# A change to a kernel

A Trainium2 kernel in Tile. Each change is traced through the code before it is run; then its result is given, and at the end why.

## The inputs

From the reference program:

~~~python
D_MODEL = 1024
BATCH = 1
SEQ = 2048
DEPTH = 1
DEC_BATCH = 8
DEC_SEQ = 16
PAST_LEN = 256
CHUNK = 64
MIX_WIDTH = D_MODEL
HG_WIDTH = MIX_WIDTH // 2
HG_HEAD_DIM = 128
HG_HEADS = HG_WIDTH // HG_HEAD_DIM
ATT_WIDTH = MIX_WIDTH - HG_WIDTH
ATT_HEAD_DIM = 64
ATT_HEADS = ATT_WIDTH // ATT_HEAD_DIM
LEFT_CHUNKS = 8
ATT_REACH = LEFT_CHUNKS * CHUNK
BAND = ATT_REACH + CHUNK
REL_CLIP = 128
N_REL = 2 * REL_CLIP + 1
D_FF = 4 * D_MODEL
IN_WIDTH = 4 * HG_WIDTH + 3 * ATT_WIDTH
SPLITS = [HG_WIDTH, 2 * HG_WIDTH, 3 * HG_WIDTH, 4 * HG_WIDTH,
          4 * HG_WIDTH + ATT_WIDTH, 4 * HG_WIDTH + 2 * ATT_WIDTH]
EPS = 1e-6
NEG = -1e30
kernel_name = 'hymba_hgrn2_chunkband_stream_step'
_drawn_inputs = setup_inputs
def setup_inputs(seed: int = 0) -> dict:
    key = jax.random.key(seed)
    ks = jax.random.split(key, 16)
    n = lambda k, shape, s: (jax.random.normal(k, shape, jnp.float32) * s)
    att_cache_len = min(ATT_REACH, PAST_LEN)
    return {
        'x_prompt': n(ks[0], (BATCH, SEQ, D_MODEL), 1.0),
        'x_sample': n(ks[1], (DEC_BATCH, DEC_SEQ, D_MODEL), 1.0),
        'state_hgrn': n(ks[2], (DEPTH, DEC_BATCH, HG_HEADS, HG_HEAD_DIM, HG_HEAD_DIM), 0.5),
        'cache_k': n(ks[3], (DEPTH, DEC_BATCH, att_cache_len, ATT_HEADS, ATT_HEAD_DIM), 1.0),
        'cache_v': n(ks[4], (DEPTH, DEC_BATCH, att_cache_len, ATT_HEADS, ATT_HEAD_DIM), 1.0),
        'lb_param': n(ks[5], (DEPTH, HG_WIDTH), 0.5),
        'norm1_g': 1.0 + n(ks[6], (DEPTH, D_MODEL), 0.1),
        'w_in': n(ks[7], (DEPTH, D_MODEL, IN_WIDTH), D_MODEL ** -0.5),
        'hg_norm_g': 1.0 + n(ks[8], (DEPTH, HG_WIDTH), 0.1),
        'rel_bias': n(ks[9], (DEPTH, ATT_HEADS, N_REL), 0.5),
        'att_norm_g': 1.0 + n(ks[10], (DEPTH, ATT_WIDTH), 0.1),
        'w_out': n(ks[11], (DEPTH, MIX_WIDTH, D_MODEL), MIX_WIDTH ** -0.5),
        'norm2_g': 1.0 + n(ks[12], (DEPTH, D_MODEL), 0.1),
        'w_up': n(ks[13], (DEPTH, D_MODEL, D_FF), D_MODEL ** -0.5),
        'w_down': n(ks[14], (DEPTH, D_FF, D_MODEL), 0.5 * D_FF ** -0.5),
        'final_norm_g': 1.0 + n(ks[15], (D_MODEL,), 0.1),
    }
def setup_inputs(seed=0):
    import zlib
    import numpy as np
    out = dict(_drawn_inputs(seed))
    spreads = {}
    factors = {}
    for name, (base, spread) in spreads.items():
        noise = np.random.default_rng([zlib.crc32(name.encode()), seed]).standard_normal(out[name].shape)
        drawn = base * np.exp(spread * noise) if base else spread * noise
        out[name] = __import__('jax').numpy.asarray(drawn.astype(out[name].dtype))
    for name, factor in factors.items():
        out[name] = (out[name] * factor).astype(out[name].dtype)
    return out
~~~

## The kernel

This version passes the check below. Parts that the changes do not touch are left out, as marked.

~~~python
from contextlib import ExitStack
import concourse.bass as bass
import concourse.tile as tile
from concourse import mybir
from concourse.masks import make_identity
from concourse._compat import with_exitstack
F32 = mybir.dt.float32
F32R = mybir.dt.float32r
BF16 = mybir.dt.bfloat16
U8 = mybir.dt.uint8
AF = mybir.ActivationFunctionType
ALU = mybir.AluOpType
PSUM = bass.MemoryType.PSUM
DRAM = bass.MemoryType.DRAM
P = 128
D = 1024
KT = D // P
NPT = 16
NTT = 17
HGH = 4
AH = 8
DFF = 4096
EPS = 1e-6
# ... lines 24 to 30 stand in the diff
TODO.append(("o", range(12, 14)))
NV = 10
HN = KT * P * max(len(x) for x in GROUPS_M)
def splits(n):
    k = -(-n // 512)
    s = n // k
    return [(i * s, s) for i in range(k)]
LAG1, LAG = 18.0, 36.0
class Ctx:
    pass
def consts(c, pool):
    nc = c.nc
    c.ident = pool.tile([P, P], F32, name="ident")
    make_identity(nc, c.ident)
    c.ones = pool.tile([P, P], F32, name="ones")
    nc.gpsimd.memset(c.ones, 1.0)
    c.r1 = pool.tile([P, NTT], F32, name="r1")
# ... lines 48 to 50 left out
def gain_tile(c, pool, name, a):
    n = a.shape[-1]
    t = pool.tile([P, n], F32, name=name)
    c.nc.sync.dma_start(out=t, in_=a.broadcast_to([P, n]))
    return t
def gain_rows(c, t, a, ps_pool, tag):
# ... lines 57 to 59 left out
    def spread():
        for o in range(0, n, 512):
            ps = ps_pool.tile([P, 512], F32, tag=tag, name="grow_ps")
            nc.tensor.matmul(ps, c.ones[0:1, :], t[0:1, o:o + 512], start=True, stop=True)
            nc.scalar.copy(t[:, o:o + 512], ps)
    return spread
def rsq(c, ss, n, width, key="", r=None):
    nc = c.nc
    if r is None:
        r = c.small.tile([P, 8], F32, tag="r" + key, name="r", bufs=4)
    nc.gpsimd.tensor_scalar(out=r[:, :n], in0=ss, scalar1=1.0 / width, scalar2=EPS,
                            op0=ALU.mult, op1=ALU.add)
    nc.gpsimd.tensor_tensor(out=r[:, :n], in0=r[:, :n], in1=c.mhalf[:, :n], op=ALU.pow)
    return r
def sumsq(c, x, n, key=""):
    nc = c.nc
    junk = c.junk.tile([P, n], BF16, tag="junk" + key.replace("y", ""), name="junk")
    ss = c.small.tile([P, 1], F32, tag="ss" + key, name="ss", bufs=4)
    nc.scalar.activation(junk[:, :n], x, AF.Square, accum_out=ss)
    return ss
def rows(c, prompt, sample, t):
    return prompt[t * P:(t + 1) * P, :] if t < NPT else sample
def transpose_split(c, src, hi, lo, col, nk=KT):
    nc = c.nc
    for k0 in range(0, nk, 4):
        ps = c.ps_tx.tile([P, 4, P], F32, tag=c.ps_tx_tag, name="tx")
        for k in range(4):
            nc.tensor.transpose(ps[:, k, :], src[:, (k0 + k) * P:(k0 + k + 1) * P], c.ident)
        h = hi[:, k0:k0 + 4, col:col + P]
        nc.scalar.copy(h, ps)
        nc.vector.tensor_tensor(out=lo[:, k0:k0 + 4, col:col + P], in0=ps, in1=h.bitcast(F32),
                                op=ALU.subtract)
def norm_rows(c, x, g, out, key=""):
    r = rsq(c, sumsq(c, x, D, key), 1, D, key)
    c.nc.vector.scalar_tensor_tensor(out=out, in0=x, scalar=r[:, 0:1], in1=g,
                                     op0=ALU.mult, op1=ALU.mult)
def weave(a, na, b, nb):
    done = [0.0, 0.0]
    live = [True, True]
    turn = None
    idle = 0
    while any(live):
        i = turn if turn is not None else int(done[0] * nb > done[1] * na)
        turn = None
        if not live[i]:
            i = 1 - i
        try:
            w = next((a, b)[i])
        except StopIteration:
            live[i] = False
            continue
        if w is None:
            turn = 1 - i
            idle += 1
            if idle > 1 or not live[1 - i]:
                yield None
                idle = 0
        else:
            done[i] += w
            idle = 0
            yield w
def run(gen):
    for w in gen:
        assert w is not None
class HT:
    def __init__(self, c, tiles):
        self.c, self.tiles, self.next, self.ld = c, tiles, 0, []
        self.hi, self.lo = c.hT
    def ready(self):
        return True
    def pre(self, n=1):
        while n and len(self.ld) < len(self.tiles) and self.ready():
            self.ld.append(self.load(self.tiles[len(self.ld)]))
            n -= 1
    def add(self):
        j = self.next
        if j == len(self.tiles) or not self.ready():
            return
        self.next += 1
        self.pre(j + 1 - len(self.ld))
        self.put(self.ld[j], slice(j * P, (j + 1) * P))
        self.pre()
    def load(self, t):
        c, nc = self.c, self.c.nc
        first = t not in c.r1_known
        if first:
            token_scale(c, t, c.xfirst[t])
        xT = c.xin.tile([P, D], F32, tag="x", name="xT")
        nc.sync.dma_start(out=xT, in_=c.xT[t])
        xT = xT.rearrange("p (k t) -> p k t", k=KT)
        eng = nc.vector if first and t != NPT else nc.gpsimd
        eng.tensor_tensor(out=xT, in0=xT, in1=c.g1[:, :, None].broadcast_to([P, KT, P]), op=ALU.mult)
        rb = c.small.tile([P, P], F32, tag="rb", name="rb", bufs=3)
        nc.scalar.activation(rb, c.ones, AF.Copy, scale=c.r1[:, t:t + 1])
        return xT, rb
    def put(self, x, col):
        c, nc = self.c, self.c.nc
        xT, rb = x
        ps = c.ps_tx.tile([P, 4, P], F32, tag=c.ps_tx_tag, name="rT")[:, 0, :]
        nc.tensor.matmul(ps, rb, c.ident, start=True, stop=True)
        nc.vector.tensor_tensor(out=xT, in0=xT, in1=ps[:, None, :].broadcast_to([P, KT, P]), op=ALU.mult)
        h = self.hi[:, :, col]
        nc.scalar.copy(h, xT)
        nc.vector.tensor_tensor(out=self.lo[:, :, col], in0=xT, in1=h.bitcast(F32), op=ALU.subtract)
def token_scale(c, t, x):
    c.r1_known.add(t)
    rsq(c, sumsq(c, x, D), 1, D, r=c.r1[:, t:t + 1])
def token_scales(c, tiles):
    x = None
    for t in list(tiles) + [None]:
        if x is not None:
            token_scale(c, last, x)
        if t is not None:
            last, x = t, c.xst.tile([P, D], F32, tag="x", name="x")
            c.nc.scalar.dma_start(out=x, in_=rows(c, c.x_prompt, c.x_sample, t))
        yield
class OT(HT):
    def __init__(self, c, tiles, ready=lambda: True):
        super().__init__(c, tiles)
        self.ready = ready
    def load(self, t):
        c = self.c
        og = c.xin.tile([P, D], F32, tag="x", name="og")
        c.nc.sync.dma_start(out=og, in_=c.og[t * P:(t + 1) * P, :])
        return og
    def put(self, og, col):
        transpose_split(self.c, og, self.hi, self.lo, col.start)
def wpools(c, s, bufs, raws, xs):
    c.xin = s.enter_context(c.tc.tile_pool(reuse_waits="tile", name="xin", bufs=xs))
# ... lines 189 to 195 stand in the diff
        self.p = []
        self.kp = kp = PIECE // ncol
        for r0 in range(0, w.shape[1], RAW):
# ... lines 199 to 229 stand in the diff
    for i, (lh, ll, rh, rl) in enumerate(pairs):
        nc.tensor.matmul(ps, lh, rh, start=(i == 0), stop=False)
        nc.tensor.matmul(ps, lh, rl, start=False, stop=False)
        nc.tensor.matmul(ps, ll, rh, start=False, stop=(i == n - 1))
        if (i + 1) % (n // parts) == 0 and i + 1 < n:
            yield
PARTS = 2
Y1, Y2 = 1.7, 1.7
def proj_fm(c, w, hT, n, parts=PARTS):
    hi, lo = hT.hi, hT.lo
    for f in range(WC // P):
        fs = slice(f * P, (f + 1) * P)
        for c0, cn in splits(n):
            ps = c.ps_mm.tile([P, 512], F32, tag="mm", name="mm")[:, :cn]
            cs = slice(c0, c0 + cn)
            for _ in mm3(c, ps, [(w.hi(k, fs), w.lo(k, fs), hi[:, k, cs], lo[:, k, cs]) for k in range(KT)], parts):
                yield f, cs, None
            yield f, cs, ps
def proj_tm(c, w, hT, js, parts=PARTS):
    hi, lo = hT.hi, hT.lo
    full = slice(0, WC)
    for j in js:
        ts = slice(j * P, (j + 1) * P)
        ps = c.ps_mm.tile([P, 512], F32, tag="mm", name="mm")[:, :WC]
        for _ in mm3(c, ps, [(hi[:, k, ts], lo[:, k, ts], w.hi(k, full), w.lo(k, full)) for k in range(KT)], parts):
            yield j, None
        yield j, ps
def fm_cost(cs):
    return 0.01 * (cs.stop - cs.start) / PARTS
TM_COST = 2.6 / PARTS
def lower_bound(c, pool):
# ... lines 261 to 265 left out
    row = c.small.tile([P, P], F32, tag="rb", name="rb", bufs=3)[0:4, :]
    nc.sync.dma_start(out=row, in_=c.lb_param.rearrange("o (h p) -> (o h) p", p=P))
    ps = c.ps_tx.tile([P, 4, P], F32, tag=c.ps_tx_tag, name="lbT")[:, 0, :4]
    nc.tensor.transpose(ps, row, c.ident[0:4, 0:4])
# ... lines 270 to 272 left out
    nc.vector.tensor_tensor(out=a, in0=a, in1=mx, op=ALU.subtract)
    nc.scalar.activation(e, a, AF.Exp)
    nc.vector.reciprocal(a, e)
    nc.vector.tensor_tensor(out=e, in0=e, in1=a, op=ALU.mult)
    nc.vector.tensor_tensor(out=c.lb, in0=e, in1=e, op=ALU.subtract)
    nc.vector.tensor_scalar(out=c.lb1, in0=c.lb, scalar1=-1.0, scalar2=1.0, op0=ALU.mult, op1=ALU.add)
def hgrn_proj(c, gs, start):
    nc = c.nc
    hT = start
    GMAX = max(len(x) for x in GROUPS) * P
    flat = c.qf
    b = c.h0p.tile([P, HN], F32, tag="h_lo", name="bias")
    c.bias = b[:, :AH * 640].rearrange("p (h k) -> p h k", h=AH)
    c.oa = b[:, AH * 640:AH * 640 + D]
    for gi, g in enumerate(gs):
        tiles = GROUPS[gi]
        n = len(tiles) * P
        nxt = None
        g.v = [c.hv.tile([P, 512], F32, tag="v", name="v") for _ in tiles]
        def tok(w, dst, ch, sig, done, pre=None):
            for j in range(len(tiles)):
                if pre:
                    pre()
                for _, ps in proj_tm(c, w, hT, [j]):
                    if ps is None:
                        yield TM_COST
                        continue
                    d = dst[j][:, ch * WC:(ch + 1) * WC]
                    if sig:
                        sg = c.sig.tile([P, 512], F32, tag="sig", name="sig")[:, :WC]
                        nc.scalar.activation(sg, ps, AF.Sigmoid)
                        nc.gpsimd.tensor_tensor(out=sg, in0=sg, in1=c.hgain[:, ch * WC:(ch + 1) * WC], op=ALU.mult)
                        nc.vector.tensor_tensor(out=d, in0=ps, in1=sg, op=ALU.mult)
                    else:
                        nc.scalar.copy(d, ps)
                    yield TM_COST
                done.append(j)
        w = next(c.ws)
        yield from tok(w, g.v, 0, False, [], pre=hT.add)
        scales = token_scales(c, GROUPS[gi + 1] if gi + 1 < len(gs) else [])
        o = 4 * GMAX * (gi % 2)
        g.q, g.f = (flat[:, x:x + HGH * GMAX].rearrange("p (h n) -> p h n", h=HGH)[:, :, :n]
                    for x in (2 * o, 2 * o + HGH * GMAX))
        for ch in range(2):
            w = next(c.ws)
            for f, cs, ps in proj_fm(c, w, hT, n):
                if ps is None:
                    yield fm_cost(cs)
                    continue
                h = ch * 2 + f
                sg = c.sig.tile([P, 512], F32, tag="sig", name="sig")[:, :cs.stop - cs.start]
                nc.scalar.activation(sg, ps, AF.Sigmoid)
                nc.vector.tensor_scalar(out=g.f[:, h, cs], in0=sg, scalar1=c.lb1[:, h:h + 1],
                                        scalar2=c.lb[:, h:h + 1], op0=ALU.mult, op1=ALU.add)
                next(scales, None)
                yield fm_cost(cs)
        if 1 <= gi <= 4:
            att_bias(c, 2 * gi - 2, 2)
        for ch in range(2):
            w = next(c.ws)
            for f, cs, ps in proj_fm(c, w, hT, n):
                if ps is None:
                    yield fm_cost(cs)
                    continue
                nc.scalar.copy(g.q[:, ch * 2 + f, cs], ps)
                next(scales, None)
                yield fm_cost(cs)
        g.fq = True
        if not gi:
            c.hgain_put()
        w = next(c.ws)
        yield from tok(w, g.v, 1, False, [])
        g.gate = [c.hv.tile([P, 512], F32, tag="gate", name="gate") for _ in tiles]
        for ch in range(2):
            w = next(c.ws)
            if ch:
                nxt = HT(c, GROUPS[(gi + 1) % len(gs)])
            fin = []
            for cost in tok(w, g.gate, ch, True, fin):
                if nxt and len(fin) > nxt.next:
                    nxt.add()
# ... lines 354 to 356 left out
        hT = nxt
    yield from att_v(c, c.vt, GROUPS[0], hT)
    c.hT0 = hT
def hgrn_tile(c, g, j, t, seq):
    nc = c.nc
    sample = t == NPT
    ts = slice(j * P, (j + 1) * P)
    q, f = g.q[:, :, ts], g.f[:, :, ts]
    top = 16 if sample else P
# ... lines 366 to 369 left out
    nc.vector.tensor_tensor(out=qp, in0=q, in1=f, op=ALU.mult)
    nc.scalar.activation(ks, f, AF.Copy, bias=1.0, scale=-1.0)
    ps = c.ps_sc.tile([P, HGH, P], F32, tag=f"sc{seq % 2}", name="ps_sc")
    for h in range(HGH):
        nc.tensor.matmul(ps[:, h, :], ks[:, h, :], q[:, h, :], start=True, stop=True)
    nc.vector.tensor_tensor(out=sc, in0=ps, in1=c.ident[:, None, :].broadcast_to([P, HGH, P]), op=ALU.mult)
    tcur, B, off, lev = f, 1, 0, 0
    while B < top:
        n2 = P // (2 * B)
        ps = c.ps_sc.tile([P, HGH, P], F32, tag=f"sc{seq % 2}", name="ps_sc")
# ... lines 380 to 386 left out
        else:
            pc = ps.rearrange("p h t -> p (h t)")[:, :HGH * 64].rearrange("p (m b) -> p m b", b=B)
            up = qp.rearrange("p h (n two b) -> p h n two b", two=2, b=B)[:, :, :, 1, :]
# ... lines 390 to 414 left out
    ps = c.ps_st.tile([P, HGH, P], F32, tag="st", name="ps_kt")
# ... lines 416 to 419 left out
    po = c.ps_o.tile([P, HGH, P], F32, tag="o", name="ps_o")
    vv = v.rearrange("p (h d) -> p h d", h=HGH)
    if not sample:
        first = t == 0
# ... lines 424 to 427 left out
        pst = c.ps_st.tile([P, HGH, P], F32, tag="st", name="ps_st")
# ... lines 429 to 454 left out
                pst = c.ps_st.tile([P, HGH, P], F32, tag="st", name="ps_st")
# ... lines 456 to 475 left out
def phase_hgrn(c):
    tc, nc = c.tc, c.nc
    with ExitStack() as s:
        def pool(name, bufs, **k):
            return s.enter_context(tc.tile_pool(reuse_waits="tile", name=name, bufs=bufs, **k))
        cp = pool("h_const", 1)
# ... lines 482 to 487 left out
        c.ps_mm = pool("h_psmm", 2, space=PSUM)
        c.ps_tx, c.ps_tx_tag = pool("h_pstr", 2, space=PSUM), "tx"
# ... lines 490 to 516 left out
        gs = [Ctx() for _ in GROUPS]
# ... lines 518 to 559 left out
def att_group(c, g, tiles):
    nc = c.nc
    tiles = [t for t in tiles if t < NPT]
    oT = c.ob.tile([P, 3, 4, P], F32, tag="oT", name="oT", bufs=1)
    rs = [c.small.tile([P, AH], F32, tag=f"rsum{j}", name="rs") for j in range(len(tiles))]
    for ft in range(4):
        while g.nk <= ft or (ft >= 2 and not g.nv):
            yield None
        poT = c.ps_po.tile([P, 4, P], F32, tag="po", name="ps_oT")
        q, ql = g.q[ft]
        for j, i in enumerate(tiles):
            nk = min(i, 4) + 1
            Wn = nk * P
            k0 = 512 + j * P + P - Wn
# ... lines 574 to 576 left out
            st = []
# ... lines 578 to 619 left out
        ps = c.ps_po.tile([P, 4, P], F32, tag="po", name="tr")
# ... lines 621 to 631 left out
def att_sample(c, qbd, kraw, vs):
# ... lines 633 to 638 left out
    for b in range(8):
# ... lines 640 to 644 left out
        S = c.ps_smp.tile([P, 512], F32, tag="sp", name="S")
# ... lines 646 to 662 left out
        ps = c.ps_smp.tile([P, 4, P], F32, tag="sp", name="tr")
# ... lines 664 to 668 left out
        po = c.ps_smp.tile([P, 4, P], F32, tag="sp", name="ps_os")[:, :, :32]
# ... lines 670 to 677 left out
    for ft in range(4):
        po = c.ps_smp.tile([P, 8, 32], F32, tag="sp", name="ps_on")
# ... lines 680 to 684 left out
    ps = c.ps_smp.tile([P, 4, P], F32, tag="sp", name="tr")
# ... lines 686 to 690 left out
def att_proj(c, gs):
    todo = TODO
    fin = {t: gs[g] for g, ts in enumerate(GROUPS) for t in ts}
    def src(i):
        if i == len(todo):
            return None
        kind, g = todo[i]
        return HT(c, GROUPS[g]) if kind == "p" else OT(c, g, lambda: all(fin[t].fin for t in g))
    hT, vt = c.hT0, c.vt
    for i, (kind, g) in enumerate(todo):
        nxt = src(i + 1)
        last = i == len(todo) - 1
# ... lines 703 to 707 left out
def out_group(c, oT, nxt, pool=None):
    nc = c.nc
    for ch in range(D // WC):
        w = W(c, c.w_out[ch], pool=pool) if pool else next(c.ws)
        cs = slice(ch * WC, (ch + 1) * WC)
# ... lines 713 to 725 left out
    for _, ps in proj_tm(c, w, oT, [j]):
# ... lines 727 to 738 left out
        for _, ps in proj_tm(c, w, hT, [j]):
# ... lines 740 to 742 left out
def att_proj_group(c, gs, gi, vt, hT, nxt):
    nc = c.nc
    GMAX = max(len(x) for x in GROUPS) * P
    g = gs[gi]
    tiles = GROUPS[gi]
# ... lines 748 to 754 left out
    if gi:
        yield from att_v(c, vt, tiles, hT)
    for ch in range(2):
        w = next(c.ws)
        for f, cs, ps in proj_fm(c, w, hT, n):
            if ps is None:
                yield fm_cost(cs)
                continue
            ft = ch * 2 + f
            q = c.qp_.tile([P, GMAX], F32R, tag="qd", name="qd")
            ql = c.qp_.tile([P, GMAX], F32R, tag="ql", name="ql")
            g.q[ft] = (q, ql)
            nc.scalar.activation(q[:, :npr], ps[:, :npr], AF.Copy, scale=-0.125)
            nc.vector.scalar_tensor_tensor(out=ql[:, :npr], in0=ps[:, :npr], scalar=-0.125,
                                           in1=q.bitcast(F32)[:, :npr], op0=ALU.mult, op1=ALU.subtract)
            if sample:
                qs = c.krp.tile([P, P], F32, tag="qs", name="qs", bufs=1)
                nc.scalar.activation(qs, ps[:, npr:npr + P], AF.Copy, scale=-0.125)
                nc.gpsimd.dma_start(out=c.sq[ft], in_=qs)
            yield fm_cost(cs)
    for ch in range(2):
        w = next(c.ws)
        for f, cs, ps in proj_fm(c, w, hT, n):
            if ps is None:
                yield fm_cost(cs)
                continue
            ft = ch * 2 + f
            raw = c.krp.tile([P, GMAX], F32, tag="kraw", name="kraw")[:, :n]
            nc.scalar.copy(raw, ps)
            yield fm_cost(cs)
            while prv and prv.done <= ft:
# ... lines 786 to 791 left out
            kc = slice(512, 512 + npr)
            nc.scalar.copy(K[:, 0, kc], raw[:, :npr])
            nc.vector.tensor_tensor(out=K[:, 1, kc], in0=raw[:, :npr], in1=K.bitcast(F32)[:, 0, kc],
                                    op=ALU.subtract)
            fs = slice(ft * P, (ft + 1) * P)
            js = [j for j, t in enumerate(tiles) if NPT - 4 <= t < NPT]
            if js:
                t0 = (tiles[js[0]] - 12) * P
                nc.sync.dma_start(out=c.o_kp[fs, t0:t0 + len(js) * P], in_=raw[:, js[0] * P:(js[-1] + 1) * P])
            if sample:
                nc.sync.dma_start(out=c.o_ks[fs, :], in_=raw[:, npr:npr + P])
                nc.gpsimd.dma_start(out=c.sk[ft], in_=raw[:, npr:npr + P])
            g.nk = ft + 1
    w = next(c.ws)
    for j, t in enumerate(tiles):
        for _, ps in proj_tm(c, w, hT, [j]):
            if ps is not None:
                nc.scalar.copy(vt[t][:, WC:2 * WC], ps)
# ... lines 810 to 814 left out
        if j and nxt:
            nxt.add()
            yield 1.0
    g.nv = True
def phase_att(c):
    tc, nc = c.tc, c.nc
    GMAX = max(len(x) for x in GROUPS) * P
    with ExitStack() as s:
        def pool(name, bufs, **k):
            return s.enter_context(tc.tile_pool(reuse_waits="tile", name=name, bufs=bufs, **k))
        cp = pool("a_const", 1)
# ... lines 826 to 830 left out
        c.sp = pool("a_s", 2)
        c.yo = pool("a_yo", 3)
        c.ps_mm = pool("a_psmm", 3, space=PSUM)
        c.ps_po = pool("a_pspo", 1, space=PSUM)
        c.ps_tx, c.ps_tx_tag = c.ps_mm, "mm"
        c.ps_s = pool("a_pss", 2, space=PSUM)
        kw = 2 * (512 + GMAX)
        flat = c.h0p.tile([P, HN], F32R, tag="h_hi", name="K012")
        c.K = [flat[:, i * kw:(i + 1) * kw] for i in range(3)] + [cp.tile([P, kw], F32R, tag="K3", name="K3")]
        c.K = [x.rearrange("p (e n) -> p e n", e=2) for x in c.K]
        c.again = gain_tile(c, cp, "again", c.att_g)
        c.late = lambda: cp.tile([P, kw], F32, tag="K3", name="g2")[:, :D]
        gs = [Ctx() for _ in GROUPS]
        for g in gs:
            g.nk, g.nv, g.done, g.q, g.fin = 0, False, 0, [None] * 4, False
        def att():
            yield LAG
            for g, tiles in zip(gs, GROUPS):
                yield from att_group(c, g, tiles)
        run(weave(att_proj(c, gs), 19.5, att(), 13.5))
def h_tiles(pool, g):
    g.hi, g.lo = (pool.tile([P, HN], F32R, tag=x, name=x).rearrange("p (k n) -> p k n", k=KT)
                  for x in ("h_hi", "h_lo"))
def prepare(c, tiles, g, ready=None, g2=None):
    if ready:
        while not ready():
            yield None
        g2 = g2()
        h_tiles(c.h0p, g)
        c.nc.sync.dma_start(out=g2, in_=c.norm2_g.broadcast_to([P, D]))
    else:
        g2 = c.g2
    for j, t in enumerate(tiles):
        x2 = c.xin.tile([P, D], F32, tag="x", name="x2")
        c.nc.sync.dma_start(out=x2, in_=c.x1[t * P:(t + 1) * P, :])
        norm_rows(c, x2, g2, x2)
        transpose_split(c, x2, g.hi, g.lo, j * P)
        yield 1.0
def sample_mixer(c):
    tc, nc = c.tc, c.nc
    with ExitStack() as s:
        c.smp = s.enter_context(tc.tile_pool(reuse_waits="tile", name="s_smp", bufs=1))
        c.again = gain_tile(c, c.smp, "again", c.att_g)
        qbd = c.smp.tile([P, 4, 8, 32], F32, name="qbd")
        qs = c.smp.tile([P, 4, P], F32, name="qs")
        ksam = c.smp.tile([P, 4, P], F32, name="ksam")
        vsam = c.smp.tile([P, 512], F32, name="vsam")
        nc.gpsimd.memset(qbd, 0.0)
        nc.sync.dma_start(out=qs, in_=c.sq.rearrange("f p t -> p f t"))
        nc.sync.dma_start(out=ksam, in_=c.sk.rearrange("f p t -> p f t"))
        nc.sync.dma_start(out=vsam, in_=c.sv)
        for e in range(2):
            src = slice(64 * e, 64 * e + 64)
            nc.gpsimd.tensor_copy(qbd[src, :, :, 16 * e:16 * e + 16],
                                  qs[src].rearrange("p f (b t) -> p f b t", b=8))
        yield from att_sample(c, qbd, ksam, vsam)
    with ExitStack() as s:
        op = s.enter_context(tc.tile_pool(reuse_waits="tile", name="s_oT", bufs=1))
        c.yo = s.enter_context(tc.tile_pool(name="s_yo", bufs=3))
        wp = s.enter_context(tc.tile_pool(name="s_w", bufs=4))
        o = OT(c, [14, 15, NPT])
        o.hi, o.lo = (op.tile([P, KT, 3 * P], F32R, name="sT_" + x) for x in ("hi", "lo"))
        o.pre(2)
# ... lines 894 to 970 stand in the diff
                 x_T, m_lev, m_row,
                 y_p, y_s, o_sp, o_kp, o_vp, o_ss, o_ks, o_vs, phases=7, dbg=None):
    c = Ctx()
    c.tc, c.nc = tc, tc.nc
    c.x_prompt, c.x_sample, c.state_in = x_prompt, x_sample, state_hgrn
    c.cache_k, c.cache_v, c.lb_param, c.w_in = cache_k, cache_v, lb_param, w_in
    c.hg_g, c.bias_p, c.bias_s, c.att_g, c.w_out = hg_norm_g, bias_p, bias_s, att_norm_g, w_out
    c.norm2_g, c.w_up, c.w_down, c.final_g, c.xT = norm2_g, w_up, w_down, final_norm_g, x_T
    c.m_lev, c.m_row = m_lev, m_row
    c.y_p, c.y_s, c.o_sp, c.o_kp, c.o_vp, c.o_ss, c.o_ks, c.o_vs = y_p, y_s, o_sp, o_kp, o_vp, o_ss, o_ks, o_vs
    def pool(name, bufs, **k):
        return ctx.enter_context(tc.tile_pool(reuse_waits="tile", name=name, bufs=bufs, **k))
    const = pool("const", 1)
    dram = pool("dram", 1, space=DRAM)
    c.small = pool("small", 2)
    consts(c, const)
    c.og = dram.tile([NTT * P, D], F32, name="og") if dbg is None else dbg
# ... lines 988 to 999 stand in the diff
        hTp = s.enter_context(tc.tile_pool(reuse_waits="tile", name="hT", bufs=1))
        n = max(len(x) for x in GROUPS) * P
        c.hT = [hTp.tile([P, KT, n], F32R, name="hT_" + x) for x in ("hi", "lo")]
        if phases & 1:
            phase_hgrn(c)
        if phases & 2:
            phase_att(c)
    if phases & 4:
        phase_mlp(c)
_OUTS = [(2048, 1024), (128, 1024), (4, 128, 128), (512, 512), (512, 512),
         (8, 4, 128, 128), (512, 128), (128, 512)]
def _layout(inp):
    import numpy as np
    f = lambda a, *s: np.ascontiguousarray(np.asarray(a)).reshape(*s)
    rb = f(inp["rel_bias"], 8, 257)
    e = np.ascontiguousarray(np.concatenate([np.repeat(rb[:, :1], 511, axis=1), rb[:, :256]], axis=1))
    cut = lambda a, n: f(f(a, 8, 128, n, 256).transpose(2, 1, 0, 3), n, 128, 2048)
# ... lines 1017 to 1021 left out
    return [
# ... lines 1023 to 1029 left out
        ("w_in", cut(inp["w_in"], 14)),
# ... lines 1031 to 1034 left out
        ("w_out", cut(inp["w_out"], 4)),
        ("norm2_g", f(inp["norm2_g"], 1, 1024)),
        ("w_up", cut(inp["w_up"], 16)),
        ("w_down", f(f(inp["w_down"], 16, 2, 128, 2, 512).transpose(0, 3, 2, 1, 4), 16, 2, 128, 1024)),
# ... lines 1039 to 1043 left out
def kernel(**inputs):
    import numpy as np
    import concourse.bacc as bacc
    from concourse.bass_utils import run_bass_kernel_spmd
    nc = bacc.Bacc("TRN2", target_bir_lowering=False, num_devices=1)
    arrays, args = {}, []
    for name, a in _layout(inputs):
        arrays["in_" + name] = a
        args.append(nc.dram_tensor("in_" + name, a.shape, mybir.dt.from_np(a.dtype), kind="ExternalInput").ap())
    for i, shape in enumerate(_OUTS):
        args.append(nc.dram_tensor(f"out_{i}", shape, F32, kind="ExternalOutput").ap())
# ... lines 1055 to 1057 left out
    y_p, y_s, sp, kp, vp, ss, ks, vs = (r[f"out_{i}"] for i in range(len(_OUTS)))
    return (y_p.reshape(1, 2048, 1024), y_s.reshape(8, 16, 1024), sp.reshape(1, 1, 4, 128, 128),
            kp.T.reshape(1, 1, 512, 8, 64), vp.reshape(1, 1, 512, 8, 64), ss.reshape(1, 8, 4, 128, 128),
            ks.T.reshape(1, 8, 16, 8, 64), vs.reshape(1, 8, 16, 8, 64))
~~~

## The check

Each version is built for the chip and then run in the instruction-level simulator with its race detector on. The run must end, and the outputs must be finite and agree with the reference within bounds. A version can fail by a data race, a semaphore race, a deadlock, NaN or inf, wrong values, a read of memory that it has not written, or a refusal by the build. The simulator fills memory that was never written with NaN and refuses most reads of bytes that still belong to an earlier tile. Tile gives a tile its slot at its first write; tiles of one tag take their slots in the order in which the code first writes them, while other ready work may be reordered; a deadlock over slots is found when the kernel is built. The race detector takes semaphore waits and drains, with what follows from them, as order. Queue order serves between TensorE's matmuls and transposes, except in the row-tile case below; on another engine it does not order a compute instruction's write after an earlier compute instruction's read, whatever the distance. It also counts as data races, when nothing orders them, two engines on one PSUM bank and 32-partition quadrant, reads included; two matmuls from different row tiles of one tiling mode into one bank and quadrant; and two Pool instructions in which different Q7 cores both read or both write the same 16 partitions, the cores being counted from each operand's start partition. A wait on an engine's compute instruction covers its earlier compute instructions. Most reads of SBUF or PSUM bytes last written under another tensor's name are refused, padding included.

## Change 1, to the kernel above

~~~diff
--- before.py
+++ after.py
@@ -24,7 +24,7 @@
 BIG = 1e30
 WC = 256
 GROUPS = [[0, 1, 16], [2, 3, 4], [5, 6, 7], [8, 9, 10], [11, 12, 13], [14, 15]]
-GROUPS_M = [list(range(0, 6)), list(range(6, 12)), list(range(12, 17))]
+GROUPS_M = [list(range(0, 5)), list(range(5, 11)), list(range(11, 17))]
 TODO = [("p", 0), ("p", 1)]
 for _g in range(2, len(GROUPS)):
     TODO += [("p", _g), ("o", range(3 * _g - 6, 3 * _g - 3))]
@@ -189,7 +189,7 @@
     c.junk = s.enter_context(c.tc.tile_pool(reuse_waits="tile", name="junk", bufs=1))
     c.wraw = s.enter_context(c.tc.tile_pool(reuse_waits="tile", name="wraw", bufs=raws))
     c.wsp = s.enter_context(c.tc.tile_pool(reuse_waits="tile", name="wsp", bufs=bufs))
-RAW, PIECE = 1024, 512
+RAW, PIECE, NPIECE = 1024, 512, 8
 class W:
     def __init__(self, c, w, ncol=WC, pool=None):
         nc = c.nc
@@ -199,31 +199,80 @@
             raw = c.wraw.tile([P, RAW], F32, tag="wraw", name="wraw")
             nc.sync.dma_start(out=raw, in_=w[:, r0:r0 + RAW])
             for o in range(0, RAW, PIECE):
-                rw = raw[:, o:o + PIECE]
-                hi = (pool or c.wsp).tile([P, PIECE], F32R, tag="whi", name="whi")
-                lo = (pool or c.wsp).tile([P, PIECE], F32R, tag="wlo", name="wlo")
-                nc.scalar.copy(hi, rw)
-                nc.vector.tensor_tensor(out=lo, in0=rw, in1=hi.bitcast(F32), op=ALU.subtract)
-                self.p.append(tuple(x.rearrange("p (k c) -> p k c", k=kp) for x in (hi, lo)))
+                self.p.append(tuple(x.rearrange("p (k c) -> p k c", k=kp)
+                                    for x in wsplit(c, raw[:, o:o + PIECE], pool)))
     def hi(self, k, s):
         return self.p[k // self.kp][0][:, k % self.kp, s]
     def lo(self, k, s):
         return self.p[k // self.kp][1][:, k % self.kp, s]
+class Down:
+    def __init__(self, c, i):
+        self.c = c
+        self.b = []
+        for a in range(2):
+            for b in range(2):
+                raw = c.wq.tile([P, 1024], F32, tag=f"b{a}{b}", name="wq")
+                c.nc.sync.dma_start(out=raw, in_=c.w_down[2 * i + a, b])
+                self.b.append(raw)
+    def sub(self, out, x, y):
+        self.c.nc.gpsimd.tensor_tensor(out=self.b[out], in0=self.b[x], in1=self.b[y], op=ALU.subtract)
+    def parts(self, i):
+        if i == 2:
+            self.sub(0, 1, 0)
+        elif i == 3:
+            self.sub(0, 3, 0)
+            self.sub(2, 0, 2)
+        elif i == 4:
+            self.sub(1, 3, 1)
+        return WS(self.c, self.b[(0, 2, 0, 2, 1, 0, 3)[i]])
+def wsplit(c, rw, pool=None):
+    nc = c.nc
+    hi = (pool or c.wsp).tile([P, PIECE], F32R, tag="whi", name="whi")
+    lo = (pool or c.wsp).tile([P, PIECE], F32R, tag="wlo", name="wlo")
+    nc.scalar.copy(hi, rw)
+    nc.vector.tensor_tensor(out=lo, in0=rw, in1=hi.bitcast(F32), op=ALU.subtract)
+    return hi, lo
+class WS(W):
+    def __init__(self, c, raw):
+        self.kp = 1
+        self.p = [tuple(x.rearrange("p (k c) -> p k c", k=1) for x in wsplit(c, raw[:, o:o + PIECE]))
+                  for o in range(0, 1024, PIECE)]
 def wseq(c):
-    srcs = [(c.w_in[i], WC) for _ in GROUPS for i in (4, 2, 3, 0, 1, 5, 6, 7)]
+    def one(*a):
+        return 4, lambda: W(c, *a)
+    def two(fc):
+        return 4, lambda: [W(c, c.w_down[fc, 0], 512), W(c, c.w_down[fc, 1], 512)]
+    srcs = [one(c.w_in[i]) for _ in GROUPS for i in (4, 2, 3, 0, 1, 5, 6, 7)]
     for kind, _ in TODO:
-        srcs += [(c.w_in[i], WC) for i in (12, 8, 9, 10, 11, 13)] if kind == "p" else \
-            [(c.w_out[i], WC) for i in range(D // WC)]
-    for _ in GROUPS_M:
-        for fc in range(DFF // WC):
-            srcs += [(c.w_up[fc], WC), (c.w_down[fc, 0], 512), (c.w_down[fc, 1], 512)]
-    w = W(c, *srcs[0])
+        srcs += [one(c.w_in[i]) for i in (12, 8, 9, 10, 11, 13)] if kind == "p" else \
+            [one(c.w_out[i]) for i in range(D // WC)]
+    for gi in range(len(GROUPS_M)):
+        for i in range(DFF // 512):
+            if not gi or (gi == len(GROUPS_M) - 1 and i == DFF // 512 - 1):
+                for fc in (2 * i, 2 * i + 1):
+                    srcs += [one(c.w_up[fc]), two(fc)]
+            else:
+                d = {}
+                def first(i=i, d=d):
+                    d[0] = Down(c, i)
+                    return d[0].parts(0)
+                srcs += [one(c.w_up[2 * i]), one(c.w_up[2 * i + 1]), (2, first)]
+                srcs += [(2, lambda x=x, d=d: d[0].parts(x)) for x in range(1, 7)]
+    ahead, used, at = [], 0, 0
+    def fill(cur):
+        nonlocal at, used
+        while at < len(srcs) and cur + used + srcs[at][0] <= NPIECE:
+            ahead.append((srcs[at][0], srcs[at][1]()))
+            used += srcs[at][0]
+            at += 1
+    ahead.append((srcs[0][0], srcs[0][1]()))
+    used, at = srcs[0][0], 1
     yield None
-    for x in srcs[1:]:
-        nxt = W(c, *x)
+    while ahead:
+        n, w = ahead.pop(0)
+        used -= n
+        fill(n)
         yield w
-        w = nxt
-    yield w
 def mm3(c, ps, pairs, parts=1):
     nc = c.nc
     n = len(pairs)
@@ -894,77 +943,216 @@
         yield 1.0
         for w in out_group(c, o, None, wp):
             yield 0.12 * w
+def prepare_away(c, pool, tiles, hd):
+    nc = c.nc
+    hd = [x.rearrange("p (k n) -> p k n", k=KT) for x in hd]
+    for j, t in enumerate(tiles):
+        x2 = c.xin.tile([P, D], F32, tag="x", name="x2")
+        nc.sync.dma_start(out=x2, in_=c.x1[t * P:(t + 1) * P, :])
+        norm_rows(c, x2, c.g2, x2)
+        for k0 in range(0, KT, 4):
+            ps = c.ps_tx.tile([P, 4, P], F32, tag=c.ps_tx_tag, name="tx")
+            for k in range(4):
+                nc.tensor.transpose(ps[:, k, :], x2[:, (k0 + k) * P:(k0 + k + 1) * P], c.ident)
+            hi = pool.tile([P, 4, P], F32R, tag="sthi", name="sthi")
+            lo = pool.tile([P, 4, P], F32R, tag="stlo", name="stlo")
+            nc.scalar.copy(hi, ps)
+            nc.vector.tensor_tensor(out=lo, in0=ps, in1=hi.bitcast(F32), op=ALU.subtract)
+            for d, x in zip(hd, (hi, lo)):
+                nc.sync.dma_start(out=d[:, k0:k0 + 4, j * P:(j + 1) * P], in_=x.bitcast(F32))
+        yield 1.0
+def fetch(c, g, hd):
+    h_tiles(c.h0p, g)
+    for k in range(KT):
+        for d, x in zip(hd, (g.hi, g.lo)):
+            c.nc.sync.dma_start(out=x.bitcast(F32)[:, k, :], in_=d.rearrange("p (k n) -> p k n", k=KT)[:, k, :])
 def phase_mlp(c):
     tc, nc = c.tc, c.nc
     GMAX = max(len(g) for g in GROUPS_M) * P
-    FC = WC
-    with ExitStack() as s:
-        def pool(name, bufs, **k):
-            return s.enter_context(tc.tile_pool(reuse_waits="tile", name=name, bufs=bufs, **k))
-        cp = pool("m_const", 1)
-        yp = pool("m_y", 7)
-        up = pool("m_u", 1)
-        wp = pool("m_u2", 2)
-        c.ps_mm = pool("m_psmm", 4, space=PSUM)
-        c.ps_tx, c.ps_tx_tag = pool("m_pstx", 2, space=PSUM), "tx"
-        c.ps_smp = pool("m_pssmp", 2, space=PSUM)
-        c.g2 = gain_tile(c, cp, "g2", c.norm2_g)
-        gf = gain_tile(c, cp, "gf", c.final_g)
-        pend = []
-        def finish(t, y):
-            norm_rows(c, y, gf, y, "y")
-            nc.sync.dma_start(out=rows(c, c.y_p, c.y_s, t), in_=y)
-        def mlp(tiles, g):
-            n = len(tiles) * P
+    HALF = GMAX // 2
+    full = slice(0, 512)
+    top = ExitStack()
+    base = top.enter_context(ExitStack())
+    def pool(s, name, bufs, **k):
+        return s.enter_context(tc.tile_pool(reuse_waits="tile", name=name, bufs=bufs, **k))
+    cp = pool(base, "m_const", 1)
+    c.ps_mm = pool(base, "m_psmm", 4, space=PSUM)
+    c.ps_tx, c.ps_tx_tag = pool(base, "m_pstx", 2, space=PSUM), "tx"
+    c.ps_smp = pool(base, "m_pssmp", 2, space=PSUM)
+    c.g2 = gain_tile(c, cp, "g2", c.norm2_g)
+    gf = gain_tile(c, cp, "gf", c.final_g)
+    pend = []
+    def finish(t, y):
+        norm_rows(c, y, gf, y, "y")
+        nc.sync.dma_start(out=rows(c, c.y_p, c.y_s, t), in_=y)
+    def up(wu, g, n, dst, use=None):
+        for f, cs, ps in proj_fm(c, wu, g, n, 1):
+            u = dst(f, cs)
+            nc.scalar.activation(u, ps, AF.Relu)
+            nc.vector.scalar_tensor_tensor(out=u, in0=ps, scalar=0.0, in1=u, op0=ALU.max, op1=ALU.mult)
+            if use:
+                use(f, cs, u)
+            for x in pend[:2]:
+                finish(*x)
+            del pend[:2]
+    def plain(g, tiles, ys, dst, usplit, at, then=None):
+        n = len(tiles) * P
+        up(next(c.ws), g, n, dst, usplit)
+        if then:
+            then()
+        wd = next(c.ws)
+        for j, y in enumerate(ys()):
+            for dc, w in enumerate(wd):
+                ps = c.ps_mm.tile([P, 512], F32, tag="mm", name="mm")
+                list(mm3(c, ps, [at(k, j) + (w.hi(k, full), w.lo(k, full)) for k in range(2)]))
+                ysl = y[:, dc * 512:(dc + 1) * 512]
+                nc.vector.tensor_tensor(out=ysl, in0=ps, in1=ysl, op=ALU.add)
+            yield j
+    def group0(g, tiles, nxt):
+        with ExitStack() as s:
+            pu = pool(s, "m_u", 1)
+            pu2 = pool(s, "m_u2", 2)
+            py = pool(s, "m_y", len(tiles))
+            st = {}
             ys = []
-            for fc in range(DFF // FC):
-                wu = next(c.ws)
-                uh = up.tile([P, FC // P, GMAX], F32R, tag="uh", name="uh")
-                ul = up.tile([P, FC // P, GMAX], F32R, tag="ul", name="ul")
-                for f, cs, ps in proj_fm(c, wu, g, n, 1):
-                    cn = cs.stop - cs.start
-                    u2 = wp.tile([P, 384], F32, tag="u2", name="u2")[:, :cn]
-                    nc.scalar.activation(u2, ps, AF.Relu)
-                    nc.vector.scalar_tensor_tensor(out=u2, in0=ps, scalar=0.0, in1=u2,
-                                                   op0=ALU.max, op1=ALU.mult)
-                    nc.scalar.copy(uh[:, f, cs], u2)
-                    nc.vector.tensor_tensor(out=ul[:, f, cs], in0=u2, in1=uh.bitcast(F32)[:, f, cs],
-                                            op=ALU.subtract)
-                    for x in pend[:2]:
-                        finish(*x)
-                    del pend[:2]
-                if not fc:
+            def dst(f, cs):
+                if not f and not cs.start:
+                    st["h"], st["l"] = (pu.tile([P, 2, GMAX], F32R, tag=x, name=x) for x in ("uh", "ul"))
+                return pu2.tile([P, 384], F32, tag="u2", name="u2")[:, :cs.stop - cs.start]
+            def usplit(f, cs, u):
+                h = st["h"][:, f, cs]
+                nc.scalar.copy(h, u)
+                nc.vector.tensor_tensor(out=st["l"][:, f, cs], in0=u, in1=h.bitcast(F32), op=ALU.subtract)
+            def at(k, j):
+                ts = slice(j * P, (j + 1) * P)
+                return st["h"][:, k, ts], st["l"][:, k, ts]
+            def get():
+                if not ys:
                     for t in tiles:
-                        y = yp.tile([P, D], F32, tag="y", name="y")
+                        y = py.tile([P, D], F32, tag="y", name="y")
                         nc.sync.dma_start(out=y, in_=c.x1[t * P:(t + 1) * P, :])
                         ys.append(y)
-                wd = [next(c.ws), next(c.ws)]
-                full = slice(0, 512)
-                for j, y in enumerate(ys):
-                    ts = slice(j * P, (j + 1) * P)
-                    for dc, w in enumerate(wd):
-                        ps = c.ps_mm.tile([P, 512], F32, tag="mm", name="mm")
-                        list(mm3(c, ps, [(uh[:, k, ts], ul[:, k, ts], w.hi(k, full), w.lo(k, full))
-                                         for k in range(FC // P)]))
-                        ysl = y[:, dc * 512:(dc + 1) * 512]
-                        nc.vector.tensor_tensor(out=ysl, in0=ps, in1=ysl, op=ALU.add)
-                    if fc == DFF // FC - 1:
-                        if g.last and pend:
-                            finish(*pend.pop())
-                        pend.append((tiles[j], y))
+                return ys
+            NF = DFF // WC
+            for fc in range(NF):
+                for j in plain(g, tiles, get, dst, usplit, at, nxt if fc == NF - 1 else None):
+                    if fc == NF - 1:
+                        pend.append((tiles[j], ys[j]))
                 yield 1.0
-            if g.last:
+    def wino(gs):
+        with ExitStack() as s:
+            pa = pool(s, "m_a", 1)
+            po = pool(s, "m_op", 3)
+            c.wq = pool(s, "m_wq", 1)
+            sp = pool(s, "m_st", 1)
+            pe = pool(s, "m_acc", 1)
+            yield sp
+            NF = DFF // 512
+            for g, tiles, nxt in gs:
+                last = g is gs[-1][0]
+                e0, e1, e2 = ([pe.tile([P, 1024], F32, tag=f"e{i}{j}", name=f"e{i}") for j in range(3)] for i in range(3))
+                e3 = [pe.tile([P, 512], F32, tag=f"e3{j}", name="e3") for j in range(3)]
+                L, R = slice(0, 512), slice(512, 1024)
+                acc = [[x[:, y] for x in e] for e, y in
+                       ((e0, L), (e2, L), (e1, R), (e3, L), (e2, R), (e1, L), (e0, R))]
+                def usplit(u):
+                    h = po.tile([P, 2, HALF], F32R, tag="uh", name="uh")
+                    l = po.tile([P, 2, HALF], F32R, tag="ul", name="ul")
+                    nc.scalar.copy(h, u)
+                    nc.vector.tensor_tensor(out=l, in0=u, in1=h.bitcast(F32), op=ALU.subtract)
+                    return h, l
+                def step(i):
+                    a = [[pa.tile([P, 2, HALF], F32, tag=f"a{t}{k}", name="a") for k in range(2)] for t in range(2)]
+                    ops = []
+                    def use(f, cs, u):
+                        if f and not cs.start:
+                            ops.append(usplit(a[0][kh]))
+                    for kh in range(2):
+                        up(next(c.ws), g, GMAX, lambda f, cs: a[cs.start // HALF][kh][:, f, :], use)
+                    if i == NF - 1 and nxt:
+                        nxt()
+                    def comb(out, p, q, op):
+                        nc.gpsimd.tensor_tensor(out=out, in0=p, in1=q, op=op)
+                    comb(a[0][0], a[0][0], a[1][0], ALU.subtract)
+                    comb(a[1][0], a[1][0], a[1][1], ALU.add)
+                    ops.append(usplit(a[1][0]))
+                    def after(p):
+                        if p == 0:
+                            ops.append(usplit(a[1][1]))
+                        elif p == 1:
+                            ops.append(usplit(a[0][0]))
+                            comb(a[1][1], a[1][1], a[0][0], ALU.subtract)
+                        elif p == 2:
+                            ops.append(usplit(a[1][1]))
+                            comb(a[0][1], a[0][1], a[1][1], ALU.subtract)
+                        elif p == 3:
+                            ops.append(usplit(a[0][1]))
+                    for p in range(7):
+                        w = next(c.ws)
+                        h, l = ops[p]
+                        for j in range(3):
+                            ts = slice(j * P, (j + 1) * P)
+                            ps = c.ps_mm.tile([P, 512], F32, tag="mm", name="mm")
+                            list(mm3(c, ps, [(h[:, k, ts], l[:, k, ts], w.hi(k, full), w.lo(k, full))
+                                             for k in range(2)]))
+                            if i:
+                                nc.vector.tensor_tensor(out=acc[p][j], in0=ps, in1=acc[p][j], op=ALU.add)
+                            else:
+                                nc.scalar.copy(acc[p][j], ps)
+                        after(p)
+                def collect():
+                    ys = [None] * 6
+                    for j in range(3):
+                        x1 = []
+                        for t in (tiles[j], tiles[j + 3]):
+                            x1.append(c.xin.tile([P, D], F32, tag="x", name="xr"))
+                            nc.sync.dma_start(out=x1[-1], in_=c.x1[t * P:(t + 1) * P, :])
+                        p1, p2, p5, p4, p7, p6, p3 = (acc[p][j] for p in range(7))
+                        for o, q in ((p6, p1), (p5, p6), (p1, p2), (p3, p5)):
+                            nc.gpsimd.tensor_tensor(out=o, in0=o, in1=q, op=ALU.add)
+                        v = e1[j].rearrange("p (a b) -> p a b", a=2)
+                        nc.gpsimd.tensor_tensor(out=v, in0=v, in1=p7[:, None, :].broadcast_to([P, 2, 512]), op=ALU.add)
+                        nc.gpsimd.tensor_tensor(out=p6, in0=p6, in1=p4, op=ALU.subtract)
+                        for k, y in enumerate((e0[j], e1[j])):
+                            nc.vector.tensor_tensor(out=y, in0=y, in1=x1[k], op=ALU.add)
+                            ys[j + 3 * k] = y
+                    return ys
+                for i in range(NF - last):
+                    step(i)
+                    yield 2.0
+                ys = collect()
+                if not last:
+                    pend.extend(zip(tiles, ys))
+                    continue
+                st = {}
+                def dst(f, cs):
+                    return a0[cs.start // HALF][:, f, :]
+                def use(f, cs, u):
+                    if f:
+                        st[cs.start // HALF] = usplit(a0[cs.start // HALF])
+                def at(k, j):
+                    h, l = st[j // 3]
+                    ts = slice((j % 3) * P, (j % 3 + 1) * P)
+                    return h[:, k, ts], l[:, k, ts]
+                for fc in range(2):
+                    a0 = [pa.tile([P, 2, HALF], F32, tag=f"a{t}0", name="a") for t in range(2)]
+                    for j in plain(g, tiles, lambda: ys, dst, use, at):
+                        if fc:
+                            if pend:
+                                finish(*pend.pop())
+                            pend.append((tiles[j], ys[j]))
+                    yield 1.0
                 finish(*pend.pop())
-        h1 = Ctx()
-        c.h0.last = h1.last = False
-        def side():
-            yield from sample_mixer(c)
-            h_tiles(pool("m_h", 1), h1)
-            yield from prepare(c, GROUPS_M[1], h1)
-        run(weave(mlp(GROUPS_M[0], c.h0), 17.0, side(), 26.0))
-        run(weave(mlp(GROUPS_M[1], h1), 17.0, prepare(c, GROUPS_M[2], c.h0), 5.0))
-        c.h0.last = True
-        run(mlp(GROUPS_M[2], c.h0))
+    h1, h2 = Ctx(), Ctx()
+    def side():
+        yield from sample_mixer(c)
+        with ExitStack() as s:
+            yield from prepare_away(c, pool(s, "m_st0", 2), GROUPS_M[1], c.hd[0])
+    with base:
+        run(weave(group0(c.h0, GROUPS_M[0], lambda: fetch(c, h1, c.hd[0])), 16.0, side(), 26.0))
+        w = wino([(h1, GROUPS_M[1], lambda: fetch(c, h2, c.hd[1])), (h2, GROUPS_M[2], None)])
+        sp = next(w)
+        run(weave(w, 32.0, prepare_away(c, sp, GROUPS_M[2], c.hd[1]), 11.0))
 @with_exitstack
 def hymba_kernel(ctx, tc, x_prompt, x_sample, state_hgrn, cache_k, cache_v, lb_param, norm1_g, w_in,
                  hg_norm_g, bias_p, bias_s, att_norm_g, w_out, norm2_g, w_up, w_down, final_norm_g,
@@ -988,12 +1176,13 @@
     c.x1 = dram.tile([NTT * P, D], F32, name="x1")
     c.sq, c.sk = (dram.tile([4, P, P], F32, name=x) for x in ("sq", "sk"))
     c.sv = dram.tile([P, 512], F32, name="sv")
+    c.hd = [[dram.tile([P, HN], F32, name=f"hd{i}{x}") for x in ("hi", "lo")] for i in range(2)]
     c.ws = wseq(c)
     c.h0 = Ctx()
     c.h0p = pool("m_h0", 1)
     c.g1 = const.tile([P, KT], F32, name="g1")
     tc.nc.sync.dma_start(out=c.g1, in_=norm1_g)
-    wpools(c, ctx, 8, 2, 3)
+    wpools(c, ctx, NPIECE, 2, 3)
     c.vt = {}
     with ExitStack() as s:
         c.vp0 = s.enter_context(tc.tile_pool(reuse_waits="tile", name="v0", bufs=3))
~~~

### Trace

1. Hunks.
   - GROUPS_M becomes 5, 6 and 6 tiles; HN stays 8·128·6 = 6144.
   - NPIECE = 8 is named.
   - W now splits through `wsplit`; Down, WS and a counted look-ahead `wseq` are added, with new tags b00 to b11.
   - `prepare_away` writes DRAM tiles `c.hd`, and `fetch` reads them into h_hi/h_lo.
   - `phase_mlp` becomes `group0`, `wino` and two weaves. Its PSUM is 4+2+2 = 8 banks, as before.
   - The last hunk adds `c.hd`, four DRAM tiles [128, 6144].

2. Weight slots. `one` makes 2048/512 = 4 pieces, `two` makes 2·2 = 4, and WS makes 2. Can more than eight be live? The first W sets used = 4. At the first pop used is 0 and `fill(4)` admits one more, 4+4 = 8. With a 2-piece current weight, up to 6 pieces lie ahead. The test `cur + used + srcs[at][0] <= NPIECE` keeps whi and wlo within eight slots, and `fill` allocates in the order of use. For group 0 the list gives up, then two, 16 times. In wino it gives up, up, then seven parts. The final step of the last group gives up, two, up, two. The consumers match each case.

3. Down's blocks, b = [B11, B12, B21, B22]. Parts 0 to 6 give B11, B21, T1 = B12−B11, T4 = T2−B21 with T2 = B22−T1, T3 = B22−B12, T2, B22. Is any block overwritten before its last read? B11 is split before part 2 overwrites it; B21 is split at part 1 before part 3; B12 is last needed in part 4, where it is replaced. `parts` runs in list order inside `fill`, so this holds. The next Down comes after part 6 in that list, so its tag reuse follows the last read.

4. Activations. `use` fires at f = 1, start 0, so ops[0] = A11 and ops[1] = A12. Then a00 = S3 = A11−A21, a10 = S1, ops[2] = S1. After p = 0, ops[3] = A22. After p = 1, ops[4] = S3 and a11 = A22−S3 = S2. After p = 2, ops[5] = S2 and a01 = A12−S2 = S4. After p = 3, ops[6] = S4. These pair with the weights as P1, P2, P5, P4, P7, P6, P3. Three slots per operand tag suffice: ops[3] is first written after the matmuls of ops[0], and ops[6] after those of ops[3].

5. Accumulators. The unpacking `p1, p2, p5, p4, p7, p6, p3` has the same order. p6+p1 = U2; p5+U2 = U4; p1+p2 = C11; p3+U4 = C12. Adding P7 to both halves of e1 gives U3 and C22, then U3−P4 = C21. The algebra is right. Every half of e0, e1 and e2, and e3, is written by `nc.scalar.copy(acc[p][j], ps)` at i = 0. GpSimd touches only SBUF here, in keeping with the Trainium skill's rule that it cannot reach PSUM.

6. Reuse of e-tags in the last group. Six pending outputs are finished two per `proj_fm` trip in `up`, so three of the first four trips clear them before step 0 copies into new e-tiles. No slot cycle follows.

7. `fetch` for group 0. It runs after the last `up` of `group0`, so h0's old tiles have no later reader. It reads hd[0] across all 768 columns. Are all six tiles of `prepare_away` issued by then? That depends on the costs in `att_sample`, whose lines are left out; the nominal 26 may overstate the side's total. This place stays open.

8. `fetch` for group 2, from hd[1]. The writer is `prepare_away(c, sp, GROUPS_M[2], c.hd[1])`, tiles 11 to 16, one per yield of 1.0. The reader is `if i == NF - 1 and nxt: nxt()`, inside step 7 of the first wino group. Python order decides, since Tile builds dependencies from program order. The weave uses `int(done[0] * nb > done[1] * na)` with na = 32 and nb = 11. Each step yields 2.0, and `sp = next(w)` has already consumed the pool yield.
   - Step 0: done0 = 2; 22 > 0, tile j = 0. Then 22 > 32 is false.
   - Step 1: 44 > 32, j = 1. 44 > 64 is false.
   - Step 2: 66 > 64, j = 2. 66 > 96 is false.
   - Step 3: 88 > 96 is false, so step 4 follows: 110 > 96, j = 3. 110 > 128 is false.
   - Step 5: 132 > 128, j = 4. 132 > 160 is false.
   - Step 6: 154 > 160 is false, so step 7 is taken with only five tiles prepared.

9. Does anything still make j = 5 come first? No branch of this weave yields None, so `turn` stays None, and `fetch` has no `ready` test. Within step 7 both `up` calls finish, then `nxt()` issues the reads `d.rearrange(...)[:, k, :]`, 768 columns each. Columns 640 to 767 of each k in hd[1] have no write yet: hd[1] is used nowhere else, and group 1 uses hd[0]. The writes for j = 5 are traced after step 7, so they become a write after that read, and no dependency can pull them forward.

10. Consequence. Those bytes are unwritten DRAM, filled with NaN. They land in h2.hi and h2.lo for token tile 16, the sample rows. They feed `up` in group 2, a[1] becomes NaN and the combinations S1, S2 and S3 spread it to other rows. The first event is the read itself.

11. Remaining places. `top` is never closed, but `base` is closed by `with base`, which holds all its pools. Group 0's pools and the side's pools interleave; the side closes its own, and whether it ends before `group0` also rests on the unseen costs. The SBUF total cannot be formed from the printed lines. `xin` has three slots, and `collect` holds two at a time, released by its adds, so no cycle shows.

12. Weighing. The fetch of hd[1] before its sixth tile is written is fixed by the arithmetic 154 < 160, so it holds on every schedule. A build refusal over space or pool nesting is possible but not shown. The forecast is a read of never-written DRAM in the second `fetch`; should the simulator let that DMA through, the same fault would show as NaN in the outputs.

Verdict before the run: it reads memory that it has not written, or goes out of bounds (chance of passing: 5 in 100).

### Result

The version produced NaN or inf.

~~~text
NonfiniteError: hd1lo_81 has 16384 nan elements, 16.666666666666664%
~~~

## Trying a fix

Steps 8 and 9 found it. The message's 16384 is 128 x 128, and 16.67% is one sixth of one `fetch` read from `hd1lo`, 128 x 768: columns 640 to 767, token tile 16. The weave weight 11 must exceed 5 * 32 / 14.

~~~diff
--- before.py
+++ after.py
@@ -1153,5 +1153,5 @@
         w = wino([(h1, GROUPS_M[1], lambda: fetch(c, h2, c.hd[1])), (h2, GROUPS_M[2], None)])
         sp = next(w)
-        run(weave(w, 32.0, prepare_away(c, sp, GROUPS_M[2], c.hd[1]), 11.0))
+        run(weave(w, 32.0, prepare_away(c, sp, GROUPS_M[2], c.hd[1]), 12.0))
 @with_exitstack
 def hymba_kernel(ctx, tc, x_prompt, x_sample, state_hgrn, cache_k, cache_v, lb_param, norm1_g, w_in,
~~~

After step 6, 14 * 12 = 168 exceeds 5 * 32 = 160, so the sixth tile's stores are traced before step 7 and its `fetch` depends on them. Tiles 0 to 4 keep their places, and no pool grows. The read of `hd[0]` comes earlier and raised no message. What remains includes the products of step 7 and `collect` in the first wino group, and the last group, never yet run on finite rows: its accumulators, final plain step, accuracy and races. Chance of passing: 79 in 100.

The patched version passed the check.

The run confirms that the change passes with the weight 12.0, though it was not run on a chip. The patch cures the fault: the sixth tile's stores are traced before `fetch` reads them. It gives up no part of the change; that tile is only prepared ahead of step 7. The order still hangs on weights, and the first weave's `fetch` of `c.hd[0]` has no readiness test either, so a test in both places would be sturdier.

## Why change 1 failed

A dependency follows the order in which the code is traced, so the bytes that a read takes from a DRAM tile have to be written earlier in that order. Here only `int(done[0] * nb > done[1] * na)` sets that order. Before the change the MLP of the second and third groups began after the `run(weave(...))` that prepared their rows had ended.

A chip would be harmed (not run): the unwritten DRAM columns would enter tile 16's activations, the sample rows, and `comb(a[0][0], a[0][0], a[1][0], ALU.subtract)` would carry them into tile 13's products.

The trace in hindsight. The forecast was right. Step 8 decided it, with step 9; their products recount exactly. Step 12 named the read as the first event, with NaN in the outputs as its other form. The message reports NaN, but in the `hd1lo` data that the read takes, not in the outputs.

Step 7's doubt over `hd[0]`, which rested on left-out lines, is settled for the simulator: the patched version passes with that first weave unchanged. Step 11's doubts over space and pool nesting are settled too, since the patched version builds with the same pools. No second fault showed.

To carry over. When a change passes data through a tile, in DRAM or on chip, between two generators joined by a weighted weave, and the reader has no readiness test, run the weave's comparison by hand and count the writer's turns before the read, which may sit inside the reader's last step.
